# A change to a kernel

A Trainium2 kernel in raw Bass. Each change is traced through the code before it is run; then its result is given, and at the end why.

## The inputs

From the reference program:

~~~python
D_MODEL = 1024
BATCH = 1
SEQ = 256
DEPTH = 2
HEAD_DIM = 64
EPS = 1e-6
DA_HEADS = 4
DA_QK = HEAD_DIM
DA_V = 2 * HEAD_DIM
DA_WIDTH = DA_HEADS * DA_V
Q_BLOCK = 128
ROPE_THETA = 500000.0
ROT_DIM = HEAD_DIM // 4
SC_WIDTH = 256
SC_GROUPS = 4
CONV_W = 3
GLA_HEADS = 4
GLA_DK = 32
GLA_DV = 64
GLA_KW = GLA_HEADS * GLA_DK
GLA_VW = GLA_HEADS * GLA_DV
GLA_GATE_RANK = 16
GLA_GATE_TEMP = 16.0
GLA_CHUNK = 64
MIX_WIDTH = DA_WIDTH + SC_WIDTH + GLA_VW
IN_SIZES = (DA_HEADS * 2 * DA_QK, DA_HEADS * 2 * DA_QK, DA_WIDTH,
            SC_WIDTH, SC_WIDTH, SC_WIDTH,
            GLA_KW, GLA_KW, GLA_VW, GLA_VW, GLA_GATE_RANK)
IN_WIDTH = 3088
PEER_HEADS = 8
PEER_NKEYS = 128
PEER_EXPERTS = PEER_NKEYS * PEER_NKEYS
PEER_HALF = 128
PEER_QDIM = 2 * PEER_HALF
PEER_TOPK = 16
PEER_TOKEN_BLOCK = 128
GRID_W = 64
CTX_LEN = 256
N_MOD = 6
NORM_EPS = 1e-6
LN_EPS = 1e-5
A_WIDTH = 3 * D_MODEL // 4
A_HEAD_DIM = 64
A_HEADS = A_WIDTH // A_HEAD_DIM
A_RANK_W = 64
A_RANK_A = 64
def setup_inputs(seed=0):
    out = dict(first_inputs(seed))
    for name, value in second_inputs(seed + 1).items():
        if name != "x":
            out[name + "_2"] = value
    return out
def setup_inputs(seed=0):
    import zlib
    import numpy as np
    out = dict(_drawn_inputs(seed))
    spreads = {}
    factors = {'diff_norm': 2.687,
     'gla_norm': 3.771,
     'norm_ffn': 3.918,
     'l0_norm1_2': 4.778,
     'l0_w2_2': 7.631,
     'l0_a0_2': 4.387,
     'l0_lnx_g_2': 29.627,
     'l0_lnx_b_2': 29.146,
     'l0_norm2_2': 12.306,
     'l1_mod_b_2': 3.251,
     'l1_norm1_2': 8.0,
     'l1_q_norm_2': 8.0,
     'l1_k_norm_2': 8.0,
     'l1_dw_b_2': 64.0,
     'l1_cn_g_2': 64.0,
     'l1_cn_b_2': 64.0,
     'l1_norm2_2': 35.703,
     'norm_f_2': 7.949}
    for name, (base, spread) in spreads.items():
        noise = np.random.default_rng([zlib.crc32(name.encode()), seed]).standard_normal(out[name].shape)
        drawn = base * np.exp(spread * noise) if base else spread * noise
        out[name] = jnp.asarray(drawn.astype(out[name].dtype))
    for name, factor in factors.items():
        out[name] = (out[name] * factor).astype(out[name].dtype)
    return out
~~~

## The kernel

This version passes the check below. Parts that the changes do not touch are left out, as marked.

~~~python
from contextlib import ExitStack, contextmanager
from itertools import accumulate, chain
import numpy as np
import concourse.bass as bass
from concourse import mybir
F32 = mybir.dt.float32
U32 = mybir.dt.uint32
I32 = mybir.dt.int32
ALU = mybir.AluOpType
ACT = mybir.ActivationFunctionType
AX_X = mybir.AxisListType.X
P = 128
D = 1024
KT = D // P
SEQ = 256
# ... lines 16 to 20 left out
GLA_H, GLA_DK, GLA_DV = 4, 32, 64
PK_H, PK_KEYS, PK_TOP = 8, 128, 16
SLOTS = PK_H * PK_TOP
# ... lines 24 to 30 left out
CH = 32
# ... lines 32 to 45 left out
    row, col = p[:, None] % CH, np.arange(CH)[None, :]
# ... lines 47 to 71 left out
    rows = []
# ... lines 73 to 76 left out
_n = [0]
# ... lines 78 to 81 left out
        sems = [s.enter_context(nc.semaphore(f"s{_n[0]}_{name}")) for name in signals]
# ... lines 83 to 98 left out
def bcast_row(row, n):
    return row.partition_broadcast(n)
class Core:
    def __init__(self, ps, tiles):
        self.ps = ps
        self.ident = tiles["ident"]
        self.ones64 = tiles["ones64"]
# ... lines 106 to 120 left out
def load_consts(nc, ctx, consts, names):
    tiles = {name: ctx.enter_context(nc.sbuf_tensor(f"c_{name}{_n[0]}", [P, consts[name].shape[1]], F32)) for name in names}
    with stage(nc, "consts_in") as (block, consts_in):
        @block.sync
        def _(sp):
            for name in names:
                sp.dma_start(tiles[name][:], consts[name]).then_inc(consts_in, 16)
            sp.wait_ge(consts_in, 16 * len(names))
# ... lines 129 to 135 left out
def norm_stage(nc, c, X, T, gain, H, HT, mods=(), early=()):
# ... lines 137 to 210 left out
def linear_stage(nc, c, W, n_chunks, width, lhs, T, put, rows=P, gate=None, first=None):
# ... lines 212 to 214 left out
    with ExitStack() as s:
        wb = [first if b == 0 and first is not None else s.enter_context(nc.sbuf_tensor(f"wb{_n[0]}_{b}", [P, kt, width], F32))
              for b in range(nb)]
        tmp = s.enter_context(nc.sbuf_tensor(f"gated{_n[0]}", [P, width], F32)) if gate else None
        with stage(nc, "w_in0", "w_in1", "w_free0", "w_free1", "sums0", "sums1", "banks_free0", "banks_free1", "dve_step",
                   "gated") as (block, w_in0, w_in1, w_free0, w_free1, sums0, sums1, free0, free1, dve_step, gated):
            w_in, w_free, sums, banks_free = (w_in0, w_in1), (w_free0, w_free1), (sums0, sums1), (free0, free1)
            def load(sp, i, b):
                sp.wait_ge(w_free[b], i + 1)
                sp.dma_start(wb[b][:], W[:, :, bass.ds((i * 2 + b) * width, width)]).then_inc(w_in[b], 16)
            @block.sync
            def _(sp):
                load_all(sp, load, w_in, pairs, n_chunks, first)
# ... lines 228 to 249 left out
            def _(dve):
                dve.sem_inc(banks_free[0], 1)
                dve.sem_inc(banks_free[1], 1)
                def store(i, b):
# ... lines 254 to 272 left out
def linear_t_stage(nc, c, W, n_chunks, blocks, HT, tokens, put, first=None):
# ... lines 274 to 276 left out
    with ExitStack() as s:
        wb = [first if b == 0 and first is not None else s.enter_context(nc.sbuf_tensor(f"wt{_n[0]}_{b}", [P, kt, width], F32))
              for b in range(2)]
        with stage(nc, "w_in0", "w_in1", "w_free0", "w_free1", "sums0", "sums1", "banks_free0", "banks_free1", "dve_step") as (
                block, w_in0, w_in1, w_free0, w_free1, sums0, sums1, free0, free1, dve_step):
            w_in, w_free, sums, banks_free = (w_in0, w_in1), (w_free0, w_free1), (sums0, sums1), (free0, free1)
            def load(sp, i, b):
                sp.wait_ge(w_free[b], i + 1)
                sp.dma_start(wb[b][:], W[:, :, bass.ds((i * 2 + b) * width, width)]).then_inc(w_in[b], 16)
            @block.sync
            def _(sp):
                load_all(sp, load, w_in, pairs, n_chunks, first)
# ... lines 289 to 310 left out
            def _(dve):
                dve.sem_inc(banks_free[0], 1)
                dve.sem_inc(banks_free[1], 1)
                def store(i, b):
                    for n in range(blocks):
                        dve.wait_ge(sums[b], i * blocks + n + 1)
                        put(dve, (i * 2 + b) * blocks + n, c.ps[b * 4 + n][:, 0:tokens]).then_inc(dve_step, 1)
                    dve.wait_ge(dve_step, (i * 2 + b) * blocks + blocks)
                    dve.sem_inc(banks_free[b], 1)
# ... lines 320 to 331 left out
        def _(pe):
            for n, (src, dst) in enumerate(jobs):
                k = src.shape[0]
                pe.transpose(slot(n, dst.shape[0]), src, c.ident[0:k, 0:k]).then_inc(turned, 1)
        @block.scalar
        def _(act):
            for n, (src, dst) in enumerate(jobs):
                if (n // 4) % 2 == 0:
                    act.wait_ge(turned, min(n - n % 4 + 4, len(jobs)))
                    act.copy(dst, slot(n, dst.shape[0])).then_inc(act_stored, 1)
        @block.vector
        def _(dve):
            for n, (src, dst) in enumerate(jobs):
                if (n // 4) % 2 == 1:
                    dve.wait_ge(turned, min(n - n % 4 + 4, len(jobs)))
                    dve.tensor_copy(dst, slot(n, dst.shape[0])).then_inc(dve_stored, 1)
PK_CHUNK = 4
PARTS = ((0, 0, 2), (0, 2, 4), (0, 4, 8), (1, 0, 4), (1, 4, 8))
SEARCHED = ((0, 0), (15, 45), (63, 118), (190, 191), (318, 264))
KNOWN = (0, 16, 64, 192, 320)
GROUP = 2
# ... lines 353 to 361 left out
    while any(tick is not None for tick, _ in heads):
# ... lines 363 to 365 left out
ROWS = 4 * SLOTS
# ... lines 367 to 379 left out
class Shares:
    def __init__(self, every):
        self.every = every
        rows = range(ROWS)
        self.tensor_rows = [m for m in rows if self.on_tensor(m)]
        self.tensor_upto = list(accumulate(int(self.on_tensor(m)) for m in rows))
        self.vector_upto = [m + 1 - n for m, n in enumerate(self.tensor_upto)]
    def on_tensor(self, m):
        _, table, n = row_of(m)
        return table == 1 and n % self.every == 1
class PeerRoom:
    def __init__(self, nc, scope, per_head, beside=None):
        def sb(name, n, dt=F32):
            return scope.enter_context(nc.sbuf_tensor(f"{name}{_n[0]}", [P, n], dt))
# ... lines 394 to 409 left out
        self.HT = self.operand(KT * 2 * P).rearrange("p (k t) -> p k t", k=KT)
# ... lines 411 to 422 left out
def peer_early(nc, scope, w_q, keys, per_head, beside=None):
    room = PeerRoom(nc, scope, per_head, beside)
    early = [(w_q_piece(*room.pieces[0]), w_q.rearrange("(k p) n -> p k n", p=P)[:, :, 0:PK_CHUNK * P])]
# ... lines 426 to 434 left out
    for _ in range(n):
        next(steps, None)
def peer(nc, c, X, H, w_q, room, per_head, u, v, base, gate_row=None, beside=None):
    T = 2
    nk, ring, raw, HT, slots_n = room.nk, room.ring, room.raw, room.HT, room.slots
    shares = Shares(2 if beside is None or len(beside.units) < len(UNITS) else 3)
    with ExitStack() as s:
        def sb(name, shape, dt=F32):
            return s.enter_context(nc.sbuf_tensor(f"{name}{_n[0]}", shape, dt))
# ... lines 444 to 450 left out
        row = room.list_of(SLOTS)
# ... lines 452 to 462 left out
        W = w_q.rearrange("(k p) n -> p k n", p=P)
        PIECES = len(room.pieces)
# ... lines 465 to 474 left out
        WIDTH = GROUP * PK_TOP
# ... lines 476 to 478 left out
        with stage(nc, "keys_turned", "keys_out", "projected", "queries_out", "scored", "scores_out", "step", "shifted",
# ... lines 480 to 483 left out
            w_in, landed = (None, *sems[0:PIECES - 1]), sems[PIECES - 1:PIECES - 1 + slots_n]
# ... lines 485 to 487 left out
            def tensor(pe):
# ... lines 489 to 493 left out
                def project(h):
                    piece = [i for i, (heads, _) in enumerate(room.pieces) if heads[0] <= h < heads[1]][0]
                    heads, place = room.pieces[piece]
# ... lines 497 to 594 left out
            def vector(dve):
# ... lines 596 to 622 left out
                def search(p):
                    t, first, last = PARTS[p]
                    nh = last - first
                    hs, rows = slice(first, last), slice(2 * first, 2 * last)
# ... lines 627 to 671 left out
                    places = slice(t * SLOTS + first * PK_TOP, t * SLOTS + last * PK_TOP)
# ... lines 673 to 772 left out
            def _(sp):
                for n in range(1, PIECES):
                    heads, place = room.pieces[n]
                    sp.dma_start(w_q_piece(heads, place), W[:, :, heads[0] * 2 * P:heads[1] * 2 * P]).then_inc(w_in[n], 16)
                if beside is not None:
                    beside.sync(sp)
            @block.gpsimd
            def _(pool):
                for m in range(ROWS):
# ... lines 782 to 785 left out
                    if m < slots_n:
                        if m in room.heads_before:
                            pool.wait_ge(projected, room.heads_before[m])
# ... lines 789 to 792 left out
                    place = t * SLOTS + n
# ... lines 794 to 801 left out
            def _(pe):
                in_order(tensor(pe), *(() if beside is None else (beside.tensor(pe), beside.tensor_chain(pe))))
            @block.scalar
            def _(act):
                in_order(scalar(act), scalar_gelus(act), scalar_diags(act), *(() if beside is None else (beside.scalar(act),)))
            @block.vector
            def _(dve):
                in_order(vector(dve), *(() if beside is None else (beside.vector(dve), beside.vector_chain(dve))))
def rope_tables_stage(nc, c, positions, ROPE):
    c1, c2 = 6.28125, 0.0019350051879882812
    c3 = float(2 * np.pi - c1 - c2)
    with ExitStack() as s:
# ... lines 814 to 818 left out
        with stage(nc, "pos_in", "dve_step", "reduced") as (block, pos_in, dve_step, reduced):
            @block.sync
            def _(sp):
                sp.dma_start(pos[:], positions).then_inc(pos_in, 16)
# ... lines 823 to 841 left out
            def _(act):
                act.wait_ge(reduced, 1)
                act.activation(ROPE[:], ang[:], ACT.Sin)
def head_norm_stage(nc, buf, sq, st, n, width, gain, eps=EPS, out_scale=None):
    b3 = buf.rearrange("p (n w) -> p n w", n=n)
    s3 = sq.rearrange("p (n w) -> p n w", n=n)
    with stage(nc, "dve_step", "mean_sq", "root") as (block, dve_step, mean_sq, root):
# ... lines 849 to 855 left out
            link(dve.reciprocal(st[:, 0:n], st[:, 2 * n:3 * n]))
            if out_scale is not None:
                link(dve.tensor_scalar(st[:, 0:n], st[:, 0:n], out_scale, None, ALU.mult))
            link(dve.tensor_tensor(b3, b3, view(st[:, 0:n], [1, n], [0, width]), ALU.mult))
            link(dve.tensor_tensor(b3, b3, view(gain, [0, n], [1, width]), ALU.mult))
        @block.scalar
# ... lines 862 to 878 stand in the diff
        W = I["w_in"][L].rearrange("(k p) n -> p k n", p=P)
        with ExitStack() as s:
            first = s.enter_context(nc.sbuf_tensor(f"w_in_first_{L}", [P, KT, IN1 // 8], F32))
            early = [(first[:], W[:, :, 0:IN1 // 8]), (LC[:], I["layer_consts"][L])]
            early += [(cw[:, b, j:j + 1], I["conv_w"][bass.ds(L, 1), j, b * P:(b + 1) * P].rearrange("a p -> p a"))
                      for j in range(3) for b in range(2)]
            norm_stage(nc, c, X, T, row("norm_mix"), H, HT, early=early)
            linear_stage(nc, c, W, 8, IN1 // 8, lambda k, t: HT[:, k, t * P:(t + 1) * P], T,
                         lambda dve, col, t, psum: dve.tensor_copy(PR[:, t, bass.ds(col, IN1 // 8)], psum), first=first)
        differential_attention(nc, c, I, L, LC, ROPE, PR, H, MT)
# ... lines 889 to 895 stand in the diff
def first_peer(nc, c, I, L, X, beside=None):
    with ExitStack() as s:
        H = s.enter_context(nc.sbuf_tensor(f"Hp{_n[0]}", [P, 2, D], F32))
        LC = s.enter_context(nc.sbuf_tensor(f"LCp{_n[0]}", [P, 3], F32))
        w_q = I["peer_w_q"][L]
        keys = [I[k][L] for k in ("peer_keys1", "peer_keys2")]
        room, early = peer_early(nc, s, w_q, keys, False, beside)
        early.append((LC[:], I["layer_consts"][L]))
        norm_stage(nc, c, X, 2, I["norm_ffn"][L], H, room.HT, early=early)
        peer(nc, c, X, H, w_q, room, False, I["peer_u"].rearrange("l e d -> (l e) d"),
             I["peer_v"].rearrange("l e d -> (l e) d"), LC[:, 2:3], None, beside)
def differential_attention(nc, c, I, L, LC, ROPE, PR, O, MT):
    with ExitStack() as s:
        def sb(name, shape, dt=F32):
            return s.enter_context(nc.sbuf_tensor(f"{name}_{_n[0]}", shape, dt))
# ... lines 911 to 924 left out
        with stage(nc, "vec_in", "dve_step", "dotted", "exped") as (block, vec_in, dve_step, dotted, exped):
            @block.sync
            def _(sp):
                for n, name in enumerate(("lam_q1", "lam_k1", "lam_q2", "lam_k2")):
                    sp.dma_start(LV[:, n, :], bcast_row(I[name][bass.ds(L, 1)].rearrange("a d -> (a d)"), P)).then_inc(vec_in, 16)
                sp.dma_start(gain[:], bcast_row(I["diff_norm"][bass.ds(L, 1)].rearrange("a d -> (a d)"), P)).then_inc(vec_in, 16)
                sp.wait_ge(vec_in, 80)
            @block.scalar
            def _(act):
                act.wait_ge(dotted, 2)
                act.activation(lst[:, 2:4], lst[:, 0:2], ACT.Exp).then_inc(exped, 1)
# ... lines 936 to 958 left out
        with nc.Fori(0, DA_HEADS) as h:
            with stage(nc, "q_staged", "scored", "dve_step", "shifted", "exped", "a_ready", "a_turned", "at_stored", "summed") as (
                    block, q_staged, scored, dve_step, shifted, exped, a_ready, a_turned, at_stored, summed):
                @block.tensor
                def _(pe):
# ... lines 964 to 974 left out
                    for b in range(2):
# ... lines 976 to 979 left out
                        ins.then_inc(summed, 1)
                @block.vector
                def _(dve):
                    link = linker(dve, dve_step)
                    dve.tensor_copy(qs[:], QT[:, bass.ds(h * 2, 2), :]).then_inc(q_staged, 1)
# ... lines 985 to 998 left out
                    for b in range(2):
                        dve.wait_ge(summed, b + 1)
                        dve.tensor_copy(OD[:, b, bass.ds(h * DA_V, DA_V)], c.ps[4 + b][:, 0:DA_V])
                @block.scalar
                def _(act):
                    for b in range(2):
                        act.wait_ge(shifted, b + 1)
                        for m in range(2):
                            act.activation(SM[:, b, m, :], SM[:, b, m, :], ACT.Exp, bias=st[:, b, 1, m:m + 1],
                                           accum_out=st[:, b, 2, m:m + 1]).then_inc(exped, 1)
                    for b in range(2):
                        act.wait_ge(a_turned, 2 * b + 2)
                        act.copy(AT[:, b], c.ps[2 + b][:, 0:2 * P].rearrange("p (a b) -> p a b", a=2)).then_inc(at_stored, 1)
        head_norm_stage(nc, OD[:].rearrange("p a b -> p (a b)"), sq[:], nst[:], 8, DA_V, gain[:], out_scale=LC[:, 1:2])
        transpose_stage(nc, c, [(OD[:, t, g * P:(g + 1) * P], MT[:, g, t * P:(t + 1) * P])
                                for g in range(4) for t in range(2)])
def short_conv(nc, c, PR, cw, MT):
    with ExitStack() as s:
        SC = s.enter_context(nc.sbuf_tensor(f"SC{_n[0]}", [P, 6, 2 * P], F32))
        Z = s.enter_context(nc.sbuf_tensor(f"Z{_n[0]}", [P, 2, 2 * P + 2], F32))
        Y = s.enter_context(nc.sbuf_tensor(f"Y{_n[0]}", [P, 2, 2 * P], F32))
        transpose_stage(nc, c, [(PR[:, t, COL_SC + g * P:COL_SC + (g + 1) * P], SC[:, g, t * P:(t + 1) * P])
                                for g in range(6) for t in range(2)])
        with stage(nc, "dve_step") as (block, dve_step):
            @block.vector
            def _(dve):
                link = linker(dve, dve_step)
                dve.memset(Z[:, :, 0:2], 0.0)
                link(dve.tensor_tensor(Z[:, :, 2:], SC[:, 2:4, :], SC[:, 4:6, :], ALU.mult))
                for b in range(2):
                    link(dve.tensor_scalar(Y[:, b, :], Z[:, b, 0:2 * P], cw[:, b, 0:1], None, ALU.mult))
                    for j in (1, 2):
# ... lines 1031 to 1037 stand in the diff
        def sb(name, shape, dt=F32):
            return s.enter_context(nc.sbuf_tensor(f"{name}_{_n[0]}", shape, dt))
        GQ = sb("GQ", [P, 2 * S_])
        VT = sb("VT", [P, 2, S_])
        LT = sb("LT", [16, S_])
        w2 = sb("gw2", [16, P])
        bg = sb("gb", [P, 1])
        gn = sb("gnorm", [P, E])
        al = sb("alpha", [P, 4, S_])
        KV = sb("KV", [P, E, S_])
# ... lines 1048 to 1053 stand in the diff
                           for b in range(2) for t in range(2)]
                        + [(PR[:, t, COL_LR:COL_LR + 16], LT[:, t * P:(t + 1) * P]) for t in range(2)])
# ... lines 1056 to 1063 stand in the diff
                engine.wait_ge(v_in[n], 64)
                return engine.tensor_tensor(part(n), part(n), view(GQ[:], [0, EP], [1, S_], off=S_), ALU.mult)
            @block.sync
            def _(sp):
                sp.dma_start(w2[:], I["gla_w_gate2"][bass.ds(L, 1)].rearrange("a r n -> (a r) n")).then_inc(w_in, 16)
                sp.dma_start(bg[:], I["gla_b_gate"][bass.ds(L, 1)].rearrange("a n -> n a")).then_inc(w_in, 16)
                sp.dma_start(gn[:], bcast_row(I["gla_norm"][bass.ds(L, 1)].rearrange("a n -> (a n)"), P)).then_inc(w_in, 16)
                sp.dma_start(scratch.rearrange("(b p) t -> p b t", p=P), VT[:]).then_inc(v_out, 16)
                sp.wait_ge(v_out, 16)
                for n in range(PARTS):
                    for h in range(GLA_H):
# ... lines 1075 to 1080 stand in the diff
                for n in range(1, PARTS):
                    outer(pool, n).then_inc(kv_ready, 1)
            @block.tensor
# ... lines 1084 to 1090 stand in the diff
                            ins = pe.matmul(c.ps[1 + t][:, e * 4:e * 4 + 4], KV[:, e, t * P:(t + 1) * P], c.headsel[:],
# ... lines 1092 to 1097 stand in the diff
                dve.wait_ge(gated, 1)
                link(dve.tensor_scalar(al[:, 0, :], c.ps[0][:, 0:S_], bg[:, 0:1], None, ALU.add))
                link(dve.tensor_scalar(al[:, 1, :], al[:, 0, :], -1.0, None, ALU.mult))
                dve.tensor_tensor(al[:, 2, :], al[:, 0, :], al[:, 1, :], ALU.max).then_inc(neg_ready, 1)
                dve.wait_ge(act_step, 2)
                dve.scalar_tensor_tensor(al[:, 3, :], al[:, 1, :], 0.0, al[:, 2, :], ALU.max, ALU.add).then_inc(soft_ready, 1)
                link(outer(dve, 0))
                dve.wait_ge(alpha_ready, 1)
                for n in range(PARTS):
                    if n:
                        dve.wait_ge(kv_ready, n)
# ... lines 1109 to 1111 left out
                    dve.scalar_tensor_tensor(part(n), part(n), GLA_DK ** -0.5, view(GQ[:], [0, EP], [1, S_]),
                                             ALU.mult, ALU.mult).then_inc(q_done, 1)
                for t in range(2):
                    dve.wait_ge(summed, t + 1)
                    dve.tensor_copy(OGb[:, t, :].rearrange("p (h e) -> p h e", h=4), view(c.ps[1 + t][:], [1, 4], [4, E]))
            @block.scalar
            def _(act):
                link = linker(act, act_step)
                act.wait_ge(neg_ready, 1)
                link(act.activation(al[:, 2, :], al[:, 2, :], ACT.Exp, scale=-1.0))
# ... lines 1122 to 1127 stand in the diff
            def _(sp):
                sp.dma_start(*early).then_inc(early_in, 16)
                sp.wait_ge(early_in, 16)
            @block.scalar
            def _(act):
                act.activation(sq[:].rearrange("p (t n) -> p t n", t=2), PR[:, :, COL_GR:COL_GR + 4 * E], ACT.Sigmoid).then_inc(sig, 1)
            @block.vector
            def _(dve):
                link = linker(dve, dve_step)
                dve.wait_ge(sig, 1)
                s3 = sq[:].rearrange("p (t n) -> p t n", t=2)
                link(dve.tensor_tensor(s3, s3, PR[:, :, COL_GR:COL_GR + 4 * E], ALU.mult))
                link(dve.tensor_tensor(OGb[:], OGb[:], s3, ALU.mult))
        transpose_stage(nc, c, [(OGb[:, t, g * P:(g + 1) * P], MT[:, 6 + g, t * P:(t + 1) * P])
                                for g in range(2) for t in range(2)])
def reverse(ap_512):
# ... lines 1144 to 1162 stand in the diff
                act.activation(sil[:], cond[:], ACT.Sigmoid).then_inc(sig, 1)
            @block.vector
            def _(dve):
# ... lines 1166 to 1179 stand in the diff
        H = s.enter_context(nc.sbuf_tensor(f"Hf{_n[0]}", [P, 2, D], F32))
        G2 = s.enter_context(nc.sbuf_tensor(f"G2{_n[0]}", [P, D], F32))
        room, early = peer_early(nc, s, w("pq"), [w("sk1"), w("sk2")], True, beside)
        early.append((G2[:], bcast_row(mod_row(seq, 5), P)))
        norm_stage(nc, c, Xq, 2, w("norm2"), H, room.HT, [(mod_row(seq, 4), mod_row(seq, 3))], early=early)
        peer(nc, c, Xq, H, w("pq"), room, True, w("pu"), w("pv"), None, G2[:], beside)
def last_mixer(nc, c, w, X, mod_row):
    with ExitStack() as mx:
        HT = mx.enter_context(nc.sbuf_tensor("last_HT", [P, KT, 4 * P], F32))
        W = w("w_in").rearrange("(k p) n -> p k n", p=P)
        width = 3 * P
        PR = mx.enter_context(nc.sbuf_tensor("last_PR", [P, 4, 1792], F32))
        columns = mx.enter_context(nc.sbuf_tensor("last_columns", [P, 96], F32))
        fs = mx.enter_context(ExitStack())
        W_first = fs.enter_context(nc.sbuf_tensor("last_w_in_first", [P, KT, width], F32))
        with ExitStack() as hs:
            H = hs.enter_context(nc.sbuf_tensor("last_H", [P, 4, D], F32))
            norm_stage(nc, c, X, 4, w("norm1"), H, HT, [(mod_row(q, 1), mod_row(q, 0)) for q in range(2)],
                       early=[(W_first[:], W[:, :, 0:width])])
        attention_conv(nc, c, w, HT, PR, columns, W_first, fs)
        GR = mx.enter_context(nc.sbuf_tensor("last_GR", [P, D], F32))
        with stage(nc, "gate_in") as (block, gate_in):
            @block.sync
            def _(sp):
                sp.dma_start(GR[:], bcast_row(mod_row(1, 2), P)).then_inc(gate_in, 16)
                sp.wait_ge(gate_in, 16)
        linear_stage(nc, c, w("w_out").rearrange("(k p) n -> p k n", p=P), 2, 512,
                     lambda k, t: HT[:, k, t * P:(t + 1) * P], 2,
                     lambda dve, col, t, src: dve.tensor_tensor(
                         X[:, 2 + t, bass.ds(col, 512)], X[:, 2 + t, bass.ds(col, 512)], src, ALU.add),
                     gate=lambda col, t: GR[:, bass.ds(col, 512)])
PAIRS = A_BLK // 2
UNITS = [(d, pair) for d in range(2) for pair in range(PAIRS)]
# ... lines 1213 to 1224 left out
class Kept:
    def __init__(self, nc, scope, consts):
        def sb(name, n):
            return scope.enter_context(nc.sbuf_tensor(f"kept_{name}", [P, n], F32))[:]
        self.at = {}
        self.scratch = nc.dram_tensor("pair_rows", (PAIRS, P, 4 * 2 * SEQ), F32, kind="Internal").ap()
        self.reset = load_consts(nc, scope, consts, ["reset"])["reset"]
        self.CP = sb("columns", 96)
# ... lines 1233 to 1240 left out
        self.rows = self.inputs[:, 0:2048].rearrange("p (n k) -> p n k", n=4)
# ... lines 1242 to 1245 left out
def rwkv_columns(nc, w, c, kept):
    with ExitStack() as s:
        rows = s.enter_context(nc.sbuf_tensor("rw_rows", [96, P], F32))
        with stage(nc, "rows_in") as (block, rows_in):
            @block.sync
            def _(sp):
                r = 0
                for name, n in (("shift_prev", 21), ("shift_next", 21), ("w0", 12), ("a0", 12), ("k_k", 6), ("k_a", 6),
# ... lines 1254 to 1257 left out
                    sp.dma_start(rows[r:r + n, :], src.rearrange("(n p) -> n p", p=P)).then_inc(rows_in, 16)
# ... lines 1259 to 1264 left out
            def _(dve):
                dve.tensor_tensor(kept.SHC, kept.CP[:, 0:21], kept.CP[:, 21:42], ALU.add).then_inc(summed, 1)
                dve.wait_ge(summed, 1)
                dve.tensor_scalar(kept.SHC, kept.SHC, -1.0, 1.0, ALU.mult, ALU.add)
                dve.tensor_scalar(kept.HB, kept.CP[:, kept.at["w0"]:kept.at["w0"] + 24], 0.5, None, ALU.mult)
                dve.tensor_scalar(kept.KAC, kept.CP[:, kept.at["k_a"]:kept.at["k_a"] + 6], -1.0, 1.0, ALU.mult,
                                  ALU.add).then_inc(dve_step, 1)
def rwkv_prelude(nc, c, w, consts, X, seq, kept, mod_row):
    S_ = SEQ
    NB = A_BLK
    with ExitStack() as s:
        def sb(name, shape, dt=F32):
            return s.enter_context(nc.sbuf_tensor(f"pre{seq}_{name}", shape, dt))
# ... lines 1278 to 1281 left out
        HT = sb("HT", [P, KT, S_])
        Z = sb("Z", [P, 21, S_])
        with ExitStack() as s2:
            first = s2.enter_context(nc.sbuf_tensor(f"pre{seq}_first", [P, KT, 3 * P], F32))
            with ExitStack() as s3:
                H = s3.enter_context(nc.sbuf_tensor(f"pre{seq}_H", [P, 2, D], F32))
                norm_stage(nc, c, X[:, 2 * seq:2 * seq + 2, :], 2, w("norm1"), H, HT, [(mod_row(seq, 1), mod_row(seq, 0))],
                           early=[(first[:], W_in[:, :, 0:3 * P])])
# ... lines 1290 to 1297 left out
        ROWS = sb("ROWS", [P, PAIRS, 4, 2, S_])
        sq = sb("sq", [P, PAIRS, 2, S_])
        order = list(range(NB, 2 * NB)) + list(range(0, NB)) + list(range(2 * NB, 21))
        def place(n):
# ... lines 1302 to 1317 left out
            def _(pe):
                for p in range(PAIRS):
                    pe.wait_ge(squared, p + 1)
                    pe.matmul(c.ps[p][:], c.ones64[:], pair(sq, p), start=True, stop=True).then_inc(summed, 1)
# ... lines 1322 to 1356 left out
            def _(sp):
                sp.wait_ge(shifted, 21)
                for p in range(PAIRS):
                    sp.wait_ge(keys_done, p + 1)
                    sp.dma_start(kept.scratch[p], ROWS[:, p].rearrange("p a b t -> p (a b t)")).then_inc(stored, 16)
                sp.wait_ge(stored, 16 * PAIRS)
class Recurrence:
    SIGNALS = ("inputs_in", "inputs_free", "gates_made", "sig_done", "v_out", "cum_done", "exps", "kv_ready", "bonus_done",
# ... lines 1365 to 1367 left out
    Q_BANKS = (3, 0, 1, 2)
    def __init__(self, nc, scope, c, w, kept, seq, ring, units=range(len(UNITS))):
        self.c, self.w, self.kept, self.seq, self.ring = c, w, kept, seq, ring
# ... lines 1371 to 1374 left out
        S_ = 2 * SEQ
# ... lines 1376 to 1380 left out
        before = self.at
# ... lines 1382 to 1401 left out
    def begin(self, sems, projected, queries_out, scored, scores_out):
        (self.inputs_in, self.inputs_free, self.gates_made, self.sig_done, self.v_out, self.cum_done, self.exps, self.kv_ready,
         self.bonus_done, self.prepared, self.turned, self.tok_out, self.products, self.masked, self.r_spread, self.b_done,
         self.b_out, self.level_done, self.squares_out, self.x_added, self.w_done, self.w_out, self.z_done, self.z_out, self.ub,
         self.ub_out, self.yr, self.r_out, self.y_added, self.q_done, self.q_out, self.own_step, self.zeroed, self.moved,
         self.stepped, self.read_out, self.chain_step, self.unit_out) = sems
        self.peer_projected, self.peer_queries_out, self.peer_scored, self.peer_scores_out = projected, queries_out, scored, scores_out
# ... lines 1409 to 1420 left out
        for u, (_, d, pair) in enumerate(self.units):
# ... lines 1422 to 1429 left out
    def tensor(self, pe):
# ... lines 1431 to 1435 left out
        for u, (_, d, pair) in enumerate(self.units):
# ... lines 1437 to 1534 left out
            for q in range(4):
                qp = slice(CH * q, CH * (q + 1))
                bank = c.ps[self.Q_BANKS[q]]
# ... lines 1538 to 1580 left out
    def scalar(self, act):
# ... lines 1582 to 1584 left out
        for u, (_, d, pair) in enumerate(self.units):
# ... lines 1586 to 1588 left out
            def gates(n, to):
                act.wait_ge(self.gates_made, 2 * u + n + 1)
                for b in range(2):
                    column = 12 * n + 6 * d + 2 * pair + b
                    ins = act.activation(to[:, b * SEQ:(b + 1) * SEQ], c.ps[n][:, b * SEQ:(b + 1) * SEQ], ACT.Tanh, scale=0.5,
                                         bias=kept.HB[:, column:column + 1])
# ... lines 1595 to 1657 left out
    def vector(self, dve):
# ... lines 1659 to 1672 left out
        for u, (_, d, pair) in enumerate(self.units):
# ... lines 1674 to 1767 left out
            for q in range(4):
                yield at(72 + 2 * q)
                dve.wait_ge(self.q_done, 4 * u + q + 1)
                bank = c.ps[self.Q_BANKS[q]]
# ... lines 1772 to 1803 left out
def rwkv_finish(nc, c, w, X, seq, kept, gate_row):
    S_ = 2 * SEQ
    def flat(buf, n):
        return buf[:, 2 * n:2 * n + 2, :].rearrange("p a b -> p (a b)")
    with ExitStack() as s:
        def sb(name, shape):
            return s.enter_context(nc.sbuf_tensor(f"fin{seq}_{name}", shape, F32))
        W = w("w_out").rearrange("(k p) n -> p k n", p=P)
# ... lines 1812 to 1821 left out
            def _(sp):
                sp.dma_start(G2[:], w("g2")).then_inc(g2_in, 16)
                sp.dma_start(GR[:], bcast_row(gate_row, P)).then_inc(rows_in, 16)
                sp.dma_start(W_first[:], W[:, :, 0:512]).then_inc(rows_in, 16)
                sp.wait_ge(rows_in, 32)
# ... lines 1827 to 1841 left out
            def _(act):
                for p in range(PAIRS):
                    act.wait_ge(var_ready, p + 1)
                    act.activation(rt[:, p], rt[:, p], ACT.Sqrt).then_inc(root, 1)
# ... lines 1846 to 1891 left out
            def _(act):
                for m in range(2):
                    act.wait_ge(over_t, m + 1)
                    act.copy(PQ[:, m].rearrange("p a b -> p (a b)"), c.ps[m][:]).then_inc(stored, 1)
            @block.vector
            def _(dve):
                for m in range(2):
                    dve.wait_ge(over_c, m + 1)
                    dve.tensor_copy(OUT[:, 6 + m, :], c.ps[4 + m][:, 0:SEQ]).then_inc(dve_step, 1)
def attention_conv(nc, c, w, HT, PR, CW_columns, W_first, first_scope):
    NQ, NKV, DH = 12, 4, 64
    COLK, COLV, COLU = 768, 1024, 1280
    with ExitStack() as s:
        def sb(name, shape, dt=F32):
            return s.enter_context(nc.sbuf_tensor(f"at_{name}", shape, dt))
        W = w("w_in").rearrange("(k p) n -> p k n", p=P)
# ... lines 1908 to 1925 left out
                def _(sp):
                    sp.dma_start(qk_gain[:, 0, :], bcast_row(w("q_norm"), P)).then_inc(gain_in, 16)
                    sp.dma_start(qk_gain[:, 1, :], bcast_row(w("k_norm"), P)).then_inc(gain_in, 16)
                    sp.wait_ge(gain_in, 32)
                @block.vector
                def _(dve):
                    dve.tensor_copy(QN[:], PR[:, 2:4, 0:NQ * DH]).then_inc(copied, 1)
                @block.scalar
                def _(act):
                    act.copy(KN[:], PR[:, :, COLK:COLK + NKV * DH]).then_inc(copied_k, 1)
# ... lines 1936 to 1959 left out
        with ExitStack() as s2:
# ... lines 1961 to 1966 left out
            with nc.Fori(0, NKV) as g:
                with stage(nc, "q_staged", "scored", "dve_step", "shifted", "exped", "turned", "at_stored", "summed") as (
# ... lines 1969 to 1992 left out
                    def _(act):
                        for u in range(6):
                            act.wait_ge(shifted, u + 1)
                            act.activation(SM[:, u, :], c.ps[u][:], ACT.Exp, bias=st[:, 1, u:u + 1], scale=scale,
                                           accum_out=st[:, 2, u:u + 1]).then_inc(exped, 1)
                    @block.vector
                    def _(dve):
# ... lines 2000 to 2010 left out
                        for u in range(6):
                            dve.wait_ge(turned, u + 1)
                            if u >= 2:
                                dve.wait_ge(summed, u - 1)
# ... lines 2015 to 2022 left out
        TAPS, PAD = 31, 15
# ... lines 2024 to 2028 left out
        rows = sb("rows", [TAPS + 6, P])
        rows2 = sb("rows2", [TAPS, P])
        CW = view(CW_columns[:], [TAPS + 6, 2], [1, TAPS + 6])
        with stage(nc, "rows_in", "sig", "glu", "zeroed") as (block, rows_in, sig, glu, zeroed):
            @block.sync
            def _(sp):
                sp.dma_start(rows[0:TAPS, :], w("dw_w")[:, 0:P]).then_inc(rows_in, 16)
                sp.dma_start(rows2[:], w("dw_w")[:, P:2 * P]).then_inc(rows_in, 16)
                for n, name in enumerate(("dw_b", "cn_g", "cn_b")):
                    sp.dma_start(rows[TAPS + 2 * n:TAPS + 2 * n + 2, :], w(name).rearrange("(n p) -> n p", p=P)).then_inc(rows_in, 16)
                sp.wait_ge(rows_in, 80)
            @block.scalar
            def _(act):
                act.activation(Y0[:], PR[:, 2:4, COLU + 256:COLU + 512], ACT.Sigmoid).then_inc(sig, 1)
            @block.vector
            def _(dve):
                dve.memset(YT[:], 0.0).then_inc(zeroed, 1)
                dve.wait_ge(sig, 1)
                dve.tensor_tensor(Y0[:], Y0[:], PR[:, 2:4, COLU:COLU + 256], ALU.mult).then_inc(glu, 1)
        transpose_stage(nc, c, [(rows[:], CW[:, 0, :]), (rows2[:], CW[:, 1, 0:TAPS])]
                        + [(Y0[:, t, m * P:(m + 1) * P], YT[:, m, PAD + t * P:PAD + (t + 1) * P]) for m in range(2) for t in range(2)])
        with stage(nc, "dve_step", "conv_done", "mean", "sq_ready", "var", "var_ready", "root", "normed", "sig") as (
                block, dve_step, conv_done, mean, sq_ready, var, var_ready, root, normed, sig):
            @block.vector
            def _(dve):
# ... lines 2054 to 2075 left out
                for m in range(2):
                    g, b = TAPS + 2 + m, TAPS + 4 + m
                    dve.tensor_scalar(acc[:, m, :], acc[:, m, :], CW[:, 0, g:g + 1], CW[:, 0, b:b + 1],
                                      ALU.mult, ALU.add).then_inc(normed, 1)
                dve.wait_ge(sig, 1)
                dve.tensor_tensor(HT[:, 6:8, 0:SEQ], acc[:], q2[:], ALU.mult)
# ... lines 2082 to 2090 left out
                ins.then_inc(var, 1)
            @block.scalar
            def _(act):
                act.wait_ge(var_ready, 1)
                act.activation(rt2[:], rt2[:], ACT.Sqrt).then_inc(root, 1)
                act.wait_ge(normed, 2)
# ... lines 2097 to 2104 stand in the diff
        return I[f"l1_{name}"]
    with ExitStack() as ctx:
        ctx.enter_context(nc.allow_non_contiguous_dma(reason="columns of small vectors"))
        c = setup(nc, ctx, consts)
        X = ctx.enter_context(nc.sbuf_tensor("X", [P, 4, D], F32))
        with stage(nc, "x_in") as (block, x_in):
            @block.sync
            def _(sp):
                sp.dma_start(X[:, 2:4, :], I["x"].rearrange("b (t p) d -> p (b t) d", p=P)).then_inc(x_in, 16)
                sp.dma_start(X[:, 0:2, :], I["ctx"].rearrange("b (t p) d -> p (b t) d", p=P)).then_inc(x_in, 16)
                sp.wait_ge(x_in, 32)
# ... lines 2116 to 2130 stand in the diff
            norm_stage(nc, c, lat, 2, I["norm_final"], lat, None)
            rwkv_prelude(nc, c, w0, consts, X, 1, kept, mod_row)
            with ExitStack() as s:
# ... lines 2134 to 2142 stand in the diff
            def _(sp):
                sp.dma_start(out.rearrange("b (t p) d -> p (b t) d", p=P), lat).then_inc(stored, 16)
                sp.wait_ge(stored, 16)
def kernel(**inputs):
    import concourse.bacc as bacc
    from concourse.bass_utils import run_bass_kernel_spmd
    nc = bacc.Bacc("TRN2", target_bir_lowering=False, num_devices=1)
    arrays, I, consts = {}, {}, {}
    def dram(name, a):
        a = np.ascontiguousarray(a)
        arrays[name] = a
        return nc.dram_tensor(name, a.shape, mybir.dt.from_np(a.dtype), kind="ExternalInput").ap()
# ... lines 2155 to 2157 left out
    for name, a in constants().items():
        consts[name] = dram(f"const_{name}", a)
    v_scratch = nc.dram_tensor("v_scratch", (GLA_H * GLA_DV, SEQ), F32, kind="Internal").ap()
    mod_dram = nc.dram_tensor("mod_rows", (2, 6 * D), F32, kind="Internal").ap()
    out = nc.dram_tensor("out", (1, SEQ, D), F32, kind="ExternalOutput").ap()
    program(nc, I, consts, out, v_scratch, mod_dram)
    r = run_bass_kernel_spmd(nc, [arrays], core_ids=[0])
    return r.results[0]["out"]
~~~

## The check

Each version is built for the chip and then run in the instruction-level simulator with its race detector on. The run must end, and the outputs must be finite and agree with the reference within bounds. A version can fail by a data race, a semaphore race, a deadlock, NaN or inf, wrong values, a read of memory that it has not written, or a refusal by the build. The simulator fills memory that was never written with NaN and refuses most reads of bytes that still belong to an earlier tile.

## Change 1, to the kernel above

~~~diff
--- before.py
+++ after.py
@@ -862,17 +862,18 @@
         def _(act):
             act.wait_ge(mean_sq, 1)
             act.activation(st[:, 2 * n:3 * n], st[:, n:2 * n], ACT.Sqrt).then_inc(root, 1)
-def first_mixer(nc, c, I, L, X, scratch, consts, ROPE):
+def first_mixer(nc, c, I, L, X, scratch, consts, ROPE, mod):
     T = 2
     def row(name):
         return I[name][L]
     with ExitStack() as mx:
         def sm(name, shape, dt=F32):
             return mx.enter_context(nc.sbuf_tensor(f"{name}_{L}", shape, dt))
-        H = sm("fb_H", [P, T, D])
+        normed = sm("fb_normed", [P, 2 * T * D])
+        H = normed[:, 0:T * D].rearrange("p (t d) -> p t d", t=T)
         LC = sm("LC", [P, 3])
         c.causal = load_consts(nc, mx, consts, ["causal"])["causal"]
-        HT = sm("fb_HT", [P, KT, T * P])
+        HT = normed[:, T * D:].rearrange("p (k t) -> p k t", k=KT)
         PR = sm("PR", [P, T, IN1])
         MT = sm("MT", [P, KT, T * P])
         cw = sm("cw", [P, 2, 3])
@@ -889,7 +890,8 @@
         short_conv(nc, c, PR, cw, MT)
         Wo = I["w_out"][L].rearrange("(k p) n -> p k n", p=P)
         Wo_first = sm("w_out_first", [P, KT, 512])
-        gla(nc, c, I, L, PR, H, MT, scratch, (Wo_first[:], Wo[:, :, 0:512]))
+        mod.room((normed[:], Wo_first[:].rearrange("p k n -> p (k n)")))
+        gla(nc, c, I, L, PR, H, MT, scratch, (Wo_first[:], Wo[:, :, 0:512]), mod)
         linear_stage(nc, c, Wo, 2, 512, lambda k, t: MT[:, k, t * P:(t + 1) * P], T,
                      lambda dve, col, t, psum: dve.tensor_tensor(
                          X[:, t, bass.ds(col, 512)], X[:, t, bass.ds(col, 512)], psum, ALU.add), first=Wo_first)
@@ -1031,7 +1033,7 @@
                         link(dve.scalar_tensor_tensor(Y[:, b, :], Z[:, b, j:j + 2 * P], cw[:, b, j:j + 1], Y[:, b, :],
                                                       ALU.mult, ALU.add))
                 link(dve.tensor_tensor(MT[:, 4:6, :], SC[:, 0:2, :], Y[:], ALU.mult))
-def gla(nc, c, I, L, PR, OG, MT, scratch, early):
+def gla(nc, c, I, L, PR, OG, MT, scratch, early, mod):
     E = GLA_DV
     S_ = 2 * P
     with ExitStack() as s:
@@ -1048,6 +1050,7 @@
         OGb = sb("OGb", [P, 2, 4 * E])
         sq = sb("gsq", [P, 2 * 4 * E])
         nst = sb("gnst", [P, 24])
+        mod.row, mod.out = sb("mod_bias", [1, 2, mod.WIDTH]), sb("mod_sums", [2, 2, mod.WIDTH])
         transpose_stage(nc, c, [(PR[:, t, COL_GQ:COL_GQ + P], GQ[:, t * P:(t + 1) * P]) for t in range(2)]
                         + [(PR[:, t, COL_GK:COL_GK + P], GQ[:, S_ + t * P:S_ + (t + 1) * P]) for t in range(2)]
                         + [(PR[:, t, COL_GV + b * P:COL_GV + (b + 1) * P], VT[:, b, t * P:(t + 1) * P])
@@ -1056,8 +1059,10 @@
         PARTS = 8
         EP = E // PARTS
         with stage(nc, "w_in", "v_out", "gated", "neg_ready", "act_step", "soft_ready", "dve_step", "alpha_ready", "kv_ready",
-                   "q_done", "summed", *[f"v_in{n}" for n in range(PARTS)]) as (
-                block, w_in, v_out, gated, neg_ready, act_step, soft_ready, dve_step, alpha_ready, kv_ready, q_done, summed, *v_in):
+                   "q_done", "summed", *[f"v_in{n}" for n in range(PARTS)], *mod.SIGNALS) as (
+                block, w_in, v_out, gated, neg_ready, act_step, soft_ready, dve_step, alpha_ready, kv_ready, q_done, summed, *sems):
+            v_in = sems[0:PARTS]
+            mod.begin(sems[PARTS:])
             def part(n):
                 return KV[:, n * EP:(n + 1) * EP, :]
             def outer(engine, n):
@@ -1075,6 +1080,9 @@
                         rows = scratch[h * E + n * EP:h * E + (n + 1) * EP, :]
                         sp.dma_start(part(n)[h * GLA_DK:(h + 1) * GLA_DK].rearrange("p e t -> p (e t)"),
                                      bcast_row(rows.rearrange("e t -> (e t)"), GLA_DK)).then_inc(v_in[n], 16)
+                    if n in (1, 3):
+                        mod.load(sp, n // 2)
+                mod.sync(sp)
                 sp.wait_ge(w_in, 48)
             @block.gpsimd
             def _(pool):
@@ -1084,7 +1092,11 @@
             def _(pe):
                 pe.wait_ge(w_in, 48)
                 pe.matmul(c.ps[0][:, 0:S_], w2[:], LT[:], start=True, stop=True).then_inc(gated, 1)
+                for i in range(mod.FIRST):
+                    mod.tensor(pe, i)
                 for n in range(PARTS):
+                    if n:
+                        mod.tensor(pe, mod.FIRST + n - 1)
                     pe.wait_ge(q_done, n + 1)
                     for t in range(2):
                         for e in range(n * EP, (n + 1) * EP):
@@ -1092,6 +1104,8 @@
                                             start=True, stop=True)
                         if n == PARTS - 1:
                             ins.then_inc(summed, 1)
+                for i in range(mod.FIRST + PARTS - 1, mod.CHUNKS):
+                    mod.tensor(pe, i)
             @block.vector
             def _(dve):
                 link = linker(dve, dve_step)
@@ -1122,6 +1136,7 @@
                 link(act.activation(al[:, 2, :], al[:, 2, :], ACT.Ln, bias=1.0))
                 act.wait_ge(soft_ready, 1)
                 act.activation(al[:, 0, :], al[:, 3, :], ACT.Exp, scale=-1.0 / 16.0).then_inc(alpha_ready, 1)
+                mod.scalar(act)
         head_norm_stage(nc, OGb[:].rearrange("p a b -> p (a b)"), sq[:], nst[:], 8, E, gn[:])
         with stage(nc, "sig", "dve_step", "early_in") as (block, sig, dve_step, early_in):
             @block.sync
@@ -1144,19 +1159,60 @@
     return bass.AP(ap_512.tensor, ap_512.offset + SEQ - 1, [list(ap_512.ap[0]), [SEQ, 2], [-1, SEQ]])
 def forward(ap_512):
     return bass.AP(ap_512.tensor, ap_512.offset, [list(ap_512.ap[0]), [SEQ, 2], [1, SEQ]])
-def modulation(nc, c, I, W, bias, rows_out):
+class Modulation:
+    SIGNALS = ("mod_in0", "mod_in1", "mod_summed", "mod_out", "mod_stored0", "mod_stored1")
+    WIDTH = 512
+    CHUNKS = 6 * D // WIDTH
+    FIRST = 4
+    def __init__(self, nc, c, silT, W, bias, rows_out):
+        self.c, self.silT, self.bias, self.rows_out = c, silT, bias, rows_out
+        self.W = W.rearrange("(k p) n -> p k n", p=P)
+    def room(self, places):
+        self.wb = [place.rearrange("p (k n) -> p k n", k=KT) for place in places]
+    def begin(self, sems):
+        in0, in1, self.mod_summed, self.mod_out, *self.mod_stored = sems
+        self.mod_in = in0, in1
+    def columns(self, i):
+        return slice(i * self.WIDTH, (i + 1) * self.WIDTH)
+    def load(self, sp, i):
+        b = i % 2
+        if i >= 2:
+            sp.wait_ge(self.mod_summed, i - 1)
+        sp.dma_start(self.wb[b], self.W[:, :, self.columns(i)]).then_inc(self.mod_in[b], 16)
+        sp.dma_start(self.row[:, b, :], bcast_row(self.bias[self.columns(i)], 1)).then_inc(self.mod_in[b], 16)
+    def store(self, sp, i):
+        sp.wait_ge(self.mod_out, i + 1)
+        sp.dma_start(self.rows_out[:, self.columns(i)], self.out[:, i % 2, :]).then_inc(self.mod_stored[i % 2], 16)
+    def sync(self, sp):
+        for i in range(self.CHUNKS):
+            if i + 2 < self.CHUNKS:
+                self.load(sp, i + 2)
+            self.store(sp, i)
+        for stored in self.mod_stored:
+            sp.wait_ge(stored, 8 * self.CHUNKS)
+    def tensor(self, pe, i):
+        b, bank = i % 2, self.c.ps[3 + i % 2]
+        pe.wait_ge(self.mod_in[b], 32 * (i // 2 + 1))
+        if i >= 2:
+            pe.wait_ge(self.mod_out, i - 1)
+        for k in range(KT):
+            pe.matmul(bank[0:2, :], self.silT[:, k:16:8], self.wb[b][:, k, :], start=(k == 0), stop=False)
+        pe.matmul(bank[0:2, :], self.c.ones64[0:1, 0:2], self.row[0:1, b, :], start=False, stop=True).then_inc(self.mod_summed, 1)
+    def scalar(self, act):
+        for i in range(self.CHUNKS):
+            act.wait_ge(self.mod_summed, i + 1)
+            if i >= 2:
+                act.wait_ge(self.mod_stored[i % 2], 16 * (i // 2))
+            act.copy(self.out[:, i % 2, :], self.c.ps[3 + i % 2][0:2, :]).then_inc(self.mod_out, 1)
+def condition(nc, c, I, silT):
     with ExitStack() as s:
         cond = s.enter_context(nc.sbuf_tensor(f"cond{_n[0]}", [16, P], F32))
         sil = s.enter_context(nc.sbuf_tensor(f"sil{_n[0]}", [16, P], F32))
-        silT = s.enter_context(nc.sbuf_tensor(f"silT{_n[0]}", [P, 16], F32))
-        out = s.enter_context(nc.sbuf_tensor(f"modout{_n[0]}", [2, 6 * D], F32))
-        with stage(nc, "cond_in", "bias_in", "sig", "silu_done") as (block, cond_in, bias_in, sig, silu_done):
+        with stage(nc, "cond_in", "sig", "silu_done") as (block, cond_in, sig, silu_done):
             @block.sync
             def _(sp):
                 sp.dma_start(cond[0:8, :], I["c_ctx"].rearrange("(k p) -> k p", p=P)).then_inc(cond_in, 16)
                 sp.dma_start(cond[8:16, :], I["c"].rearrange("b (k p) -> (b k) p", p=P)).then_inc(cond_in, 16)
-                sp.dma_start(out[:], bcast_row(bias, 2)).then_inc(bias_in, 16)
-                sp.wait_ge(bias_in, 16)
             @block.scalar
             def _(act):
                 act.wait_ge(cond_in, 32)
@@ -1166,14 +1222,6 @@
                 dve.wait_ge(sig, 1)
                 dve.tensor_tensor(sil[:], sil[:], cond[:], ALU.mult).then_inc(silu_done, 1)
         transpose_stage(nc, c, [(sil[:], silT[:])])
-        linear_stage(nc, c, W.rearrange("(k p) n -> p k n", p=P), 12, 512, lambda k, t: silT[:, k:16:8], 1,
-                     lambda dve, col, t, psum: dve.tensor_tensor(out[:, bass.ds(col, 512)], out[:, bass.ds(col, 512)],
-                                                                 psum, ALU.add), rows=2)
-        with stage(nc, "rows_stored") as (block, rows_stored):
-            @block.sync
-            def _(sp):
-                sp.dma_start(rows_out, out[:]).then_inc(rows_stored, 16)
-                sp.wait_ge(rows_stored, 16)
 def product_keys(nc, c, I, w, X, seq, mod_row, layer, beside=None):
     Xq = X[:, 2 * seq:2 * seq + 2, :]
     with ExitStack() as s:
@@ -2097,8 +2145,11 @@
                 act.activation(q2[:], acc[:], ACT.Sigmoid).then_inc(sig, 1)
 RING_BESIDE = 10
 def program(nc, I, consts, out, v_scratch, mod_dram):
+    mod_last = nc.dram_tensor("mod_rows_last", (2, 6 * D), F32, kind="Internal").ap()
     def mod_row(seq, n):
         return mod_dram[seq, n * D:(n + 1) * D]
+    def mod_row_last(seq, n):
+        return mod_last[seq, n * D:(n + 1) * D]
     def w0(name):
         return I[f"l0_{name}"]
     def w1(name):
@@ -2116,15 +2167,16 @@
         lat = X[:, 2:4, :]
         with ExitStack() as ks:
             ROPE = ks.enter_context(nc.sbuf_tensor("ROPE", [P, 2, 2, 8], F32))
+            silT = ks.enter_context(nc.sbuf_tensor("silT", [P, 16], F32))
+            condition(nc, c, I, silT)
             rope_tables_stage(nc, c, I["positions"].rearrange("b (t p) -> p t b", p=P), ROPE)
-            first_mixer(nc, c, I, 0, lat, v_scratch, consts, ROPE)
-            modulation(nc, c, I, w0("mod_w"), w0("mod_b"), mod_dram)
+            first_mixer(nc, c, I, 0, lat, v_scratch, consts, ROPE, Modulation(nc, c, silT, w0("mod_w"), w0("mod_b"), mod_dram))
             kept = Kept(nc, ks, consts)
             rwkv_columns(nc, w0, c, kept)
             rwkv_prelude(nc, c, w0, consts, X, 0, kept, mod_row)
             with ExitStack() as s:
                 first_peer(nc, c, I, 0, lat, Recurrence(nc, s, c, w0, kept, 0, RING_BESIDE, (0, 1, 2)))
-            first_mixer(nc, c, I, 1, lat, v_scratch, consts, ROPE)
+            first_mixer(nc, c, I, 1, lat, v_scratch, consts, ROPE, Modulation(nc, c, silT, w1("mod_w"), w1("mod_b"), mod_last))
             with ExitStack() as s:
                 first_peer(nc, c, I, 1, lat, Recurrence(nc, s, c, w0, kept, 0, RING_BESIDE, (3, 4, 5)))
             rwkv_finish(nc, c, w0, X, 0, kept, mod_row(0, 2))
@@ -2134,9 +2186,8 @@
                 product_keys(nc, c, I, w0, X, 0, mod_row, 0, Recurrence(nc, s, c, w0, kept, 1, RING_BESIDE))
             rwkv_finish(nc, c, w0, X, 1, kept, mod_row(1, 2))
         product_keys(nc, c, I, w0, X, 1, mod_row, 0)
-        modulation(nc, c, I, w1("mod_w"), w1("mod_b"), mod_dram)
-        last_mixer(nc, c, w1, X, mod_row)
-        product_keys(nc, c, I, w1, X, 1, mod_row, 1)
+        last_mixer(nc, c, w1, X, mod_row_last)
+        product_keys(nc, c, I, w1, X, 1, mod_row_last, 1)
         norm_stage(nc, c, lat, 2, I["norm_f"], lat, None)
         with stage(nc, "stored") as (block, stored):
             @block.sync
~~~

### Trace

1. Hunks in order.
- `first_mixer` takes `mod`; `H` and `HT` become halves of one `normed` [P, 4096].
- `mod.room` gets `normed` and `Wo_first`, and `gla` gets `mod`.
- `gla` adds `mod_bias` [1,2,512] and `mod_sums` [2,2,512], six semaphores, chunk loads on sync, chunk matmuls on tensor (banks 3 and 4), and copies on scalar.
- `modulation` becomes class `Modulation` plus `condition`; the old `linear_stage` call, row store and bias load go.
- `program` adds `mod_rows_last` and a long-lived `silT`, and the last layer reads `mod_row_last`.

2. Shapes. T*D = 2048, so `normed` has 4096 columns. `HT` takes 2048 = 8 x 256, as before. `wb[0]` views 4096 as 8 x 512, and `Wo_first` [P,8,512] flattened and split again is also 8 x 512. A chunk of W is [P,8,512], and 6*1024/512 = 12 chunks cover all columns. The DMA shapes agree.

3. Do access-pattern views work where tensors stood? `norm_stage` already receives `lat`, an AP, as its output, and `room.HT`, a rearranged AP, as its `HT`. `linear_stage` only sees slices of `HT`. Body lines of `differential_attention` are left out, so whether it uses `O` cannot be checked.

4. Are the bytes of `normed` dead when chunk 0 lands? `gla` receives `H` as `OG`, but its printed body writes and reads only `OGb`. `HT` was consumed by the input `linear_stage`. `OD` may live in `H`, but the transpose that copies it to `MT` is a stage before `short_conv`. `MT` is a separate tensor. Only three lines of the main `gla` stage, in the vector loop, are unseen.

5. Does the early load of `Wo_first` collide with chunk weights? `sp.dma_start(*early)` is in a later `gla` stage, after the main stage and the head norm. In the main stage tensor waits on every chunk load and scalar waits for `mod_summed` to reach 12. The last reads of `wb[1]` therefore finish before the stage ends, and the output weights replace them afterwards.

6. Load counts. A chunk has two DMAs on `mod_in[b]`, 32 in all. Chunks 0 and 1 go out after the v loads n=1 and n=3, without waits. `tensor(0)` waits 32 on `mod_in[0]`, `tensor(2)` 64, `tensor(10)` 192. Could a later load supply part of an earlier count? `load(2)` waits for `mod_summed` at 1, so chunk 0 has already passed its wait and finished its matmuls. `load(11)` waits for 10, meaning chunks 0 to 9 are done. The page on DMA in the Trainium skill says two DMAs in flight can fill one count between them; here both halves of a chunk are needed, and the next pair starts only after consumption.

7. PSUM. `tensor(i)` uses bank 3 or 4, while `gla` uses banks 0, 1 and 2. `tensor(2)` waits for `mod_out` at 1, i.e. chunk 0 copied; `tensor(11)` waits for 10, i.e. chunks 0 to 9 copied. Scalar copies chunk i only after `mod_summed` at i+1, so the tensor engine never writes the bank being copied. The eight matmuls and the bias one form a group: the first has start, over all 512 columns, and the Trainium skill's page on PSUM says such a start clears the bank's bits for the quadrant and overwrites. No other group opens in that bank in between.

8. Operands. `silT[:, k:16:8]` picks columns k and k+8, giving a [128,2] stationary and a [2,512] output, one bank exactly. The bias matmul has K=1: [1,2] against [1,512], both starting at partition 0. `ones64[0:1, 0:2]` must be 1.0. The constant's definition is left out; its name and the pair sums over squares fit a block of ones. The old code added bias on vector, so only the order of a sum changes.

9. Output staging. Scalar copies chunk i into `out[:, i%2]`. For i=2 it waits for `mod_stored[0]` at 16 (chunk 0 stored); for i=11 it waits for `mod_stored[1]` at 80, and five odd chunks (1, 3, 5, 7, 9) precede. Each store waits for `mod_out` at i+1. The final waits are 8*12 = 96 = six stores times 16. The DRAM rows are complete before the stage ends.

10. Is there a cycle? Tensor does `gated`, then chunks 0 to 3. `tensor(2)` needs a scalar copy, which comes after `alpha_ready`. Scalar needs `neg_ready` and `soft_ready` from vector; vector needs `gated` and `act_step`, both already reachable. `soft_ready` is incremented before vector calls `outer(dve, 0)`. None of these needs `q_done` or a part's matmul, so tensor gets past chunk 3.

11. Middle and end. Chunk 4 precedes part 1, chunk 10 part 7, then `range(11, 12)` issues chunk 11. Chunk 4 needs its load after `mod_summed` at 3, and `mod_out` at 3. Sync issues load(2), store(0), load(3), store(1), load(4), and so on: `store(1)` needs `mod_out` at 2, which scalar gives without waiting for a store. Copy 2 needs `store(0)`, already issued. All v loads precede `mod.sync`, so pool and vector are not held back by it. The loop closes for i=11 in the same order.

12. Removed code. `condition` drops `bias_in`, used only by the removed `out`. `cond` loading is still waited on by scalar at 32, vector follows `sig`, and `silT` is written by the transpose before the first mixer. Both mixers read it inside `ks`.

13. Data flow. Layer 0 rows reach `mod_dram` in mixer 0, before `rwkv_prelude`. Layer 1 rows go to `mod_last`, so `rwkv_finish` and `product_keys` for w0 still find w0 rows. `last_mixer` and the last `product_keys` get `mod_row_last`, and their inner calls take that argument. Row 0 is ctx and row 1 is c, as before.

14. Space. `normed` equals the old pair. `gla` grows by 8 KiB plus 64 bytes for `silT`. Large terms there: KV 64, PR about 24, X 16, normed 16, Wo_first 16, MT 8, mod 8, al 4, others about 16 KiB, near 172 KiB. In mixer 1 `Kept` is also live; part of it is left out, so the total cannot be formed. The semaphores in the stage are 11 + 8 + 6 = 25.

15. Weighing. No printed line yields a race, a cycle or a stale read. The riskiest new access is the chunk load into `normed` and `Wo_first` while `gla` runs; for reuse, `sp.wait_ge(self.mod_summed, i - 1)` closes it, and the later placement of `early` closes the other end. Remaining doubt lies with space in mixer 1 and the unseen lines of `differential_attention`. The forecast is a pass.

Verdict before the run: it passes the check (chance of passing: 86 in 100).

### Result

The version passed the check. It also gave the right result on a Trainium2 chip.

## Why change 1 passed

A near version failed with a semaphore race:

~~~text
SemaphoreRace: Activation (I-1728) waits for semaphore $184 s17_mod_stored >= 16, which can be met by SP (I-1270) (incremented it to 16) and also by SP (I-1275) (incremented it to 32): on hardware the wait may pass after either.
~~~

From that version to this one:

~~~diff
--- before.py
+++ after.py
@@ -1161,5 +1161,5 @@
     return bass.AP(ap_512.tensor, ap_512.offset, [list(ap_512.ap[0]), [SEQ, 2], [1, SEQ]])
 class Modulation:
-    SIGNALS = ("mod_in0", "mod_in1", "mod_summed", "mod_out", "mod_stored")
+    SIGNALS = ("mod_in0", "mod_in1", "mod_summed", "mod_out", "mod_stored0", "mod_stored1")
     WIDTH = 512
     CHUNKS = 6 * D // WIDTH
@@ -1171,5 +1171,5 @@
         self.wb = [place.rearrange("p (k n) -> p k n", k=KT) for place in places]
     def begin(self, sems):
-        in0, in1, self.mod_summed, self.mod_out, self.mod_stored = sems
+        in0, in1, self.mod_summed, self.mod_out, *self.mod_stored = sems
         self.mod_in = in0, in1
     def columns(self, i):
@@ -1183,5 +1183,5 @@
     def store(self, sp, i):
         sp.wait_ge(self.mod_out, i + 1)
-        sp.dma_start(self.rows_out[:, self.columns(i)], self.out[:, i % 2, :]).then_inc(self.mod_stored, 16)
+        sp.dma_start(self.rows_out[:, self.columns(i)], self.out[:, i % 2, :]).then_inc(self.mod_stored[i % 2], 16)
     def sync(self, sp):
         for i in range(self.CHUNKS):
@@ -1189,5 +1189,6 @@
                 self.load(sp, i + 2)
             self.store(sp, i)
-        sp.wait_ge(self.mod_stored, 16 * self.CHUNKS)
+        for stored in self.mod_stored:
+            sp.wait_ge(stored, 8 * self.CHUNKS)
     def tensor(self, pe, i):
         b, bank = i % 2, self.c.ps[3 + i % 2]
@@ -1202,5 +1203,5 @@
             act.wait_ge(self.mod_summed, i + 1)
             if i >= 2:
-                act.wait_ge(self.mod_stored, 16 * (i - 1))
+                act.wait_ge(self.mod_stored[i % 2], 16 * (i // 2))
             act.copy(self.out[:, i % 2, :], self.c.ps[3 + i % 2][0:2, :]).then_inc(self.mod_out, 1)
 def condition(nc, c, I, silT):
~~~

The easiest place to break was the reuse of the two halves of `mod_sums`. `copy(i)` may overwrite half i%2 only after the store of chunk i-2 has read it. In the near version all stores shared `mod_stored`, and the copy waited for `16 * (i - 1)`. For i=2 that is 16, but `store(1)` can be issued before that wait passes and does not wait for store 0 to complete, so stores 0 and 1 can be in flight on one count. The message says exactly that: `s17_mod_stored >= 16` can be met by SP I-1270 (to 16) and also by I-1275 (to 32). These are likely stores 0 and 1.

The rule that decides comes from the message, and the skill page on DMA agrees: two DMAs in flight on one semaphore can fill each other's count, so where a wait counts only some of them, each in-flight slot needs its own.

Now `mod_stored[i % 2]` counts one half, and the wait is `16 * (i // 2)`. `store(2)`, the next increment on that semaphore, waits for `mod_out` at 3, which `copy(2)` raises after its own wait. So at most one store per semaphore is pending. The last pair is the same: copy 11 waits for 80, five odd stores, and `store(11)` needs `mod_out` at 12. The closing waits of `8 * self.CHUNKS` are 96, six stores each.

The trace in hindsight. The forecast was right. Step 9 met the deciding lines and counted them correctly (16, 80, 96). It did not ask which stores could be in flight on one count; step 6 asked that only for the loads, and step 15 ranked the chunk loads as the riskiest access. So the ground that matters was counted but not argued. Steps 3, 4, 8 and 14 rested on left-out lines: any use of `O`, three vector lines, the value of `ones64`, and the room in mixer 1. The pass settles that it builds, fits and gives values within bounds; the correct chip run agrees. No chip run of the near version is shown.

To carry over. When a change stages DMA stores through two alternating halves, check for each wait on a store's semaphore whether a later store on that semaphore can be issued before the wait passes and before the stores that the wait counts have completed; a semaphore per half, with the next store held behind the copy, closes it here.
